# Transformer block with long convolutions, spatial gating and squared-ReLU MLP

A Trainium2 kernel in Tile, and a series of changes to it. Each change is traced through the code, then its result is given.

The kernel computes one block for 512 tokens of width 2048: modulation, long-convolution filters, input projections with gates and convolutions, output projection, two layer norms and a squared-ReLU MLP. The operands of the dense matmuls are split into a high and a low part, weight blocks stream through the pool `wts`, and most intermediates live in the 39 slots of tag "slot", the 16 of "act" and eight PSUM banks. In the filter phase each of eight parts is fetched, mixed, turned into taps and transformed; six spectra are sent by `store` to the DRAM tile `spec` and two stay in `flt.kept`. The same loop runs `x_chunk`, which consumes modulation blocks and makes the first operand pairs. Tracked reads and writes of tiles order the engines, and a slot is handed on only after the accesses to its earlier tile.

## The inputs

The reference program's inputs, by name, type and shape:

~~~text
x: float32 [1, 512, 2048]
c: float32 [1, 2048]
w_ada: float32 [1, 2048, 12288]
b_ada: float32 [1, 12288]
w_in: float32 [1, 2048, 9216]
b_in: float32 [1, 9216]
sgu_ln_g: float32 [1, 1024]
sgu_ln_b: float32 [1, 1024]
sgu_w: float32 [1, 8, 128, 128]
sgu_b: float32 [1, 8, 128]
hy_conv_w: float32 [1, 3, 3072]
hy_conv_b: float32 [1, 3072]
hy_w1: float32 [1, 33, 64]
hy_b1: float32 [1, 64]
hy_w2: float32 [1, 64, 64]
hy_b2: float32 [1, 64]
hy_freq: float32 [1, 64]
hy_w3: float32 [1, 64, 4096]
hy_skip: float32 [1, 2, 1024]
w_branch_a: float32 [1, 1024, 2048]
w_branch_b: float32 [1, 1024, 2048]
w_o: float32 [1, 2048, 2048]
b_o: float32 [1, 2048]
ln1_g: float32 [1, 2048]
ln1_b: float32 [1, 2048]
w_m1: float32 [1, 2048, 8192]
b_m1: float32 [1, 8192]
w_m2: float32 [1, 8192, 2048]
b_m2: float32 [1, 2048]
ln2_g: float32 [1, 2048]
ln2_b: float32 [1, 2048]
~~~

## The kernel

This version passes the check below.

~~~python
import math
from contextlib import ExitStack
import numpy as np
import concourse.bass as bass
import concourse.tile as tile
from concourse import mybir
from concourse._compat import with_exitstack
from concourse.masks import make_identity
F32 = mybir.dt.float32
F32R = mybir.dt.float32r
AF = mybir.ActivationFunctionType
OP = mybir.AluOpType
PSUM = bass.MemoryType.PSUM
DRAM = bass.MemoryType.DRAM
P = 128
D = 2048
L = 512
KC = D // P
W = 1024
FF = 8192
SLAB = 8
NSLAB = FF // (SLAB * P)
HID = 64
EMB = 33
LN_EPS = 1e-5
ALPHA = 2.0 ** 0.25
N2 = 2 * L
TWO_PI = 2.0 * math.pi
C1 = 6.28125
C2 = float(np.float32(np.round((TWO_PI - C1) * 2.0 ** 21) / 2.0 ** 21))
C3 = float(np.float32(TWO_PI - C1 - C2))
MAGIC = 1.5 * 2.0 ** 23
@with_exitstack
def block_kernel(ctx: ExitStack, tc: tile.TileContext, t):
    nc = tc.nc
    const = ctx.enter_context(tc.tile_pool(name="const", bufs=1))
    heap = ctx.enter_context(tc.tile_pool(name="heap", bufs=39))
    actp = ctx.enter_context(tc.tile_pool(name="actp", bufs=KC))
    wts = ctx.enter_context(tc.tile_pool(name="wts", bufs=3))
    small = ctx.enter_context(tc.tile_pool(name="small", bufs=2))
    dram = ctx.enter_context(tc.tile_pool(name="dram", bufs=1, space=DRAM))
    psum = ctx.enter_context(tc.tile_pool(name="psum", bufs=8, space=PSUM))
    ALL = slice(0, L)
    HALVES = slice(0, L // 2), slice(L // 2, L)
    def slot(name, dt=F32):
        return heap.tile([P, 512], dt, name=name, tag="slot")
    def slot_pair(name):
        return slot(name + "h", F32R), slot(name + "l", F32R)
    def act_pair(kc):
        both = actp.tile([P, 1024], F32R, name=f"act{kc}", tag="act")
        return both[:, 0:512], both[:, 512:1024]
    def bank(name):
        return psum.tile([P, 512], F32, name=name, tag="bank")
    def f32(ap):
        return ap.bitcast(F32)
    def load(dst, src):
        nc.sync.dma_start(dst, src)
        return dst
    def split(src, hi, lo):
        nc.scalar.copy(hi, src)
        nc.vector.tensor_tensor(lo, src, f32(hi), op=OP.subtract)
    def blocks():
        w_in, w_o, w1, w2 = t["w_in"], t["w_o"], t["w_m1"], t["w_m2"]
        for kp in range(8):
            for cg in (4, 5):
                yield w_in, cg, kp
        def groups():
            for cg in (6, 7, 8, 9, 14):
                yield w_in, cg
            for cg in range(4):
                if cg < 3:
                    yield w_in, 15 + cg
                yield t["w_b"], cg
            for cg in (2, 3, 10, 0, 1):
                yield w_in, cg
            for cg in range(4):
                yield t["w_a"], cg
                if cg < 3:
                    yield w_in, 11 + cg
            for cg in (0, 1, 2, 3, 3):
                yield w_o, cg
            for s in range(NSLAB):
                n = SLAB // 4
                if s == 0:
                    yield w1, 0
                for cg in range(n):
                    yield w1, s * n + cg
                for cg in (0, 1, 2, 3) if s < NSLAB - 1 else (0, 1, 2, 3, 3):
                    yield w2, s * 4 + cg
        for w, cg in groups():
            for kp in range(w.shape[1]):
                yield w, cg, kp
    class Weights:
        def __init__(self):
            self.blocks = blocks()
            self.raw, self.ready, self.ahead, self.done = [], [], 1, False
        def load(self):
            w, cg, kp = next(self.blocks, (None, 0, 0))
            if w is None:
                self.done = True
                return
            raw = wts.tile([P, 1024], F32, name="wraw", tag="wraw")
            load(raw, w[cg, kp])
            self.raw.append((raw, (w.name, cg, kp)))
        def take(self, w, cg, kp):
            while self.raw and len(self.ready) <= self.ahead:
                raw, what = self.raw.pop(0)
                hi = wts.tile([P, 1024], F32R, name="whi", tag="whi")
                lo = wts.tile([P, 1024], F32R, name="wlo", tag="wlo")
                split(raw, hi, lo)
                self.ready.append((hi, lo, what))
                self.load()
            hi, lo, what = self.ready.pop(0)
            assert what == (w.name, cg, kp), (what, w.name, cg, kp)
            return hi, lo
    weights = Weights()
    background = []
    def dense_steps(out, w, cg, pairs, act, tok=ALL, by_token=False, stages=None, tail=False):
        n = tok.stop - tok.start
        full = [bank(f"d{i}") for i in range(4)]
        out.extend(b[:, :n] for b in full)
        def products(i, kp, hi, lo):
            for j in range(2):
                kc = 2 * kp + j
                ah, al = act[kc]
                first, last = kc == 0, kc == 2 * pairs - 1
                if by_token:
                    s = slice(i * P, (i + 1) * P)
                    c = slice(512 * j, 512 * (j + 1))
                    terms = (ah[:, s], hi[:, c]), (ah[:, s], lo[:, c]), (al[:, s], hi[:, c])
                else:
                    s = slice(512 * j + i * P, 512 * j + (i + 1) * P)
                    terms = (hi[:, s], ah[:, tok]), (hi[:, s], al[:, tok]), (lo[:, s], ah[:, tok])
                for m, (a, b) in enumerate(terms):
                    nc.tensor.matmul(out[i], a, b, start=first and m == 0, stop=last and m == 2)
                if not tail or kp < pairs - 2:
                    yield
        kept = []
        for kp in range(pairs):
            hi, lo = weights.take(w, cg, kp)
            if tail and kp >= pairs - 2:
                kept.append((kp, hi, lo))
                if len(kept) == 2:
                    for i in range(4):
                        for k_ in kept:
                            for _ in products(i, *k_):
                                pass
                        for f in (stages or {}).get("tail", ()) if i == 1 else ():
                            f()
            else:
                live = [products(i, kp, hi, lo) for i in range(4)]
                for _ in range(2):
                    for g in live:
                        next(g)
            for f in (stages or {}).get(kp, ()):
                f()
            if background:
                background.pop(0)()
            yield
    def dense(*args, **kw):
        out = []
        for _ in dense_steps(out, *args, **kw):
            pass
        return out
    def rstd_of(var):
        ve, sd, y, q, r = (small.tile(list(var.shape), F32, name=f"rs{k}", tag=f"rs{k}") for k in range(5))
        nc.vector.tensor_scalar(ve, var, LN_EPS, None, op0=OP.add)
        nc.scalar.activation(sd, ve, AF.Sqrt)
        nc.vector.reciprocal(y, sd)
        nc.vector.tensor_mul(q, y, y)
        nc.vector.tensor_mul(q, q, ve)
        nc.vector.tensor_scalar(q, q, -0.5, 1.5, op0=OP.mult, op1=OP.add)
        nc.vector.tensor_mul(r, y, q)
        return r
    def cload(name, shape):
        return load(const.tile(list(shape), F32, name="c_" + name), t[name])
    hw1 = cload("hw1", (EMB, HID))
    featT = load(slot("featT")[:EMB], t["featT"])
    hcol = cload("hcol", (HID, 3))
    hw2 = cload("hw2", (HID, HID))
    bada = cload("bada", (P, 6, KC))
    cond = const.tile([P, D], F32, name="cond")
    for h in range(4):
        c_ = slice(512 * h, 512 * (h + 1))
        load(cond[:, c_], t["c"][:, c_].broadcast_to([P, 512]))
    ident = const.tile([P, P], F32, name="ident")
    make_identity(nc, ident)
    inv_d = const.tile([P, 1], F32, name="inv_d")
    nc.vector.memset(inv_d, 1.0 / D)
    mean4 = const.tile([P, P], F32, name="mean4")
    nc.vector.memset(mean4, 1.0 / 512.0)
    dots = const.tile([P, 6, KC, 2], F32, name="dots")
    mod = const.tile([P, 6, KC], F32, name="mod")
    class Modulation:
        def __init__(self, order, room=lambda: 0):
            self.order, self.raw, self.room = [(m, kc, h) for m, kc in order for h in range(2)], [], room
        def load(self):
            early = sum(r[0] for r in self.raw)
            more = early < min(self.room(), 8)
            if self.order and (more or len(self.raw) - early < 3):
                m, kc, h = self.order.pop(0)
                if more:
                    raw = actp.tile([P, 1024], F32, name="araw", tag="act")
                else:
                    raw = wts.tile([P, 1024], F32, name="araw", tag="araw")
                load(raw, t["ada"][m, kc, h])
                self.raw.append((more, raw, m, kc, h))
        def step(self):
            _, raw, m, kc, h = self.raw.pop(0)
            nc.vector.scalar_tensor_tensor(raw, raw, 1.0, cond[:, 1024 * h:1024 * (h + 1)], op0=OP.mult,
                                           op1=OP.mult, accum_out=dots[:, m, kc, h:h + 1])
            if len(self.raw) < 8:
                self.load()
    def mod_sum(m, kc):
        nc.vector.tensor_tensor(mod[:, m, kc], dots[:, m, kc, 0], dots[:, m, kc, 1], op=OP.add)
        nc.vector.tensor_tensor(mod[:, m, kc], mod[:, m, kc], bada[:, m, kc], op=OP.add)
    spec = dram.tile([2, 2, 4, 2, P, 512], F32, name="spec")
    hfb = const.tile([HID, 2], F32, name="hfb")
    nc.vector.tensor_scalar(hfb, hcol[:, 0:2], hcol[:, 2:3], None, op0=OP.mult)
    class Sine:
        def __init__(self, w, x, hid, out):
            self.out = out[:HID]
            ps = bank("flt")
            nc.tensor.matmul(ps[:HID], w, x, start=True, stop=True)
            nc.scalar.activation(self.out, ps[:HID], AF.Identity, bias=hfb[:, hid:hid + 1], scale=hcol[:, 2:3])
        def finish(self):
            s, k, x = self.out, slot("sine_k")[:HID], slot("sine_x")[:HID]
            nc.vector.tensor_scalar(k, s, 1.0 / TWO_PI, MAGIC, op0=OP.mult, op1=OP.add)
            for c in (C1, C2, C3):
                nc.vector.tensor_scalar(x, k, -MAGIC, -c, op0=OP.add, op1=OP.mult)
                nc.vector.tensor_tensor(s, s, x, op=OP.add)
            nc.vector.tensor_scalar(s, s, math.pi, -math.pi, op0=OP.min, op1=OP.max)
            nc.scalar.activation(s, s, AF.Sin)
            return s
    def table(name, tiles):
        out = [load(slot(name), t[name][i]) for i in range(tiles)]
        def columns(k):
            return out[k // 4][:, k % 4 * P:(k % 4 + 1) * P]
        return columns
    class Forward:
        def __init__(self, src, cs):
            self.src, self.cs = src, cs
        def minus(self, out, a, b):
            if self.cs:
                nc.vector.scalar_tensor_tensor(out, a, -1.0, b, op0=OP.mult, op1=OP.add)
            else:
                nc.vector.tensor_tensor(out, a, b, op=OP.subtract)
        def even(self):
            ee = bank("f_ee")
            nc.tensor.matmul(ee, fc(4 * self.cs), self.src[0], start=True, stop=True)
            self.e0, self.ea = slot("bf_e0"), slot("bf_ea")
            nc.scalar.copy(self.e0, ee)
            self.eo = bank("f_eo")
            nc.tensor.matmul(self.eo, fc(4 * self.cs + 1), self.src[2], start=True, stop=True)
        def odd(self):
            self.o = []
            for cols in ((2, 3), (6, 8)) if self.cs == 0 else ((6, 7), (2, 9)):
                o = bank("f_o")
                for i, k in enumerate(cols):
                    nc.tensor.matmul(o, fc(k), self.src[2 * i + 1], start=(i == 0), stop=(i == 1))
                self.o.append(o)
        def sums(self, tiles):
            nc.vector.tensor_tensor(self.ea, self.e0, self.eo, op=OP.add)
            self.minus(self.e0, self.e0, self.eo)
            for half, e in enumerate((self.ea, self.e0)):
                o = self.o[half]
                nc.vector.tensor_tensor(tiles[half], e, o, op=OP.add)
                self.minus(tiles[2 + half], e, o)
    PARTS = [(o, hf, cs) for o, hf in ((1, 1), (1, 0), (0, 0), (0, 1)) for cs in range(2)]
    class Filters:
        def __init__(self):
            self.one = Sine(hw1, featT, 0, slot("sine"))
            self.a2 = slot("sine")
            nc.gpsimd.memset(self.a2[HID:], 0.0)
            nc.gpsimd.memset(self.a2[HID:HID + 1, 0:1], 1.0)
            self.src, self.stores, self.kept, self.win = [], [], {}, []
        def middle(self):
            self.two = Sine(hw2, self.one.finish(), 1, self.a2)
        def ready(self):
            self.two.finish()
            self.a2 = self.a2.rearrange("h (p k) -> h k p", k=4)
        def fetch(self, n):
            o, hf, cs = PARTS[n]
            if cs == 0:
                w = [slot("w3") for _ in range(2)]
                for d in range(2):
                    load(w[d][:HID], t["w3"][o, hf, d])
                both = slot("w3p")
                load(both[HID:HID + 1], t["skip"][o, hf:hf + 1])
                self.raw = w, both
            if n == 0:
                for i in (2, 3, 0, 1):
                    self.win.append(load(actp.tile([P, 1024], F32, name="win", tag="act"), t["win"][i]))
        def mixed(self, n):
            if n % 2 == 0:
                self.w, self.sum = self.raw
                wf, wb = (w[:HID] for w in self.w)
                nc.gpsimd.tensor_tensor(self.sum[:HID], wf, wb, op=OP.add)
                nc.gpsimd.tensor_tensor(wf, wf, wb, op=OP.subtract)
        def taps(self, n):
            hf, cs = PARTS[n][1:]
            k, w = (HID, self.w[0]) if cs else (HID + 1, self.sum)
            src = []
            for cl in range(4):
                ps = bank("flt")
                nc.tensor.matmul(ps, self.a2[:k, cl, :], w[:k], start=True, stop=True)
                x = slot("flt")
                nc.scalar.copy(x, ps)
                win = self.win[2 * (1 - hf) + cl // 2][:, cl % 2 * 512:(cl % 2 + 1) * 512]
                nc.gpsimd.tensor_tensor(x, x, win, op=OP.mult)
                src.append(x)
            self.src.append(src)
        def store(self):
            for dst, x in self.stores:
                nc.sync.dma_start(dst, x)
            self.stores = []
        def transform(self, n):
            o, hf, cs = PARTS[n]
            sp = [slot("spec") for _ in range(4)]
            if o or hf:
                self.stores.extend((spec[o, hf, i, cs], sp[i]) for i in range(4))
            else:
                self.kept[hf, cs] = sp
            fw = Forward(self.src.pop(0), cs)
            fw.even()
            fw.odd()
            fw.sums(sp)
    h1 = []
    def first_input(kc, xt):
        mod_sum(slice(0, 2), kc)
        hi, lo = act_pair(kc)
        sc, sh = mod[:, 1, kc:kc + 1], mod[:, 0, kc:kc + 1]
        nc.scalar.activation(hi, xt, AF.Identity, bias=sh, scale=sc)
        nc.scalar.activation(xt, xt, AF.Identity, bias=sh, scale=sc)
        nc.gpsimd.tensor_tensor(lo, xt, f32(hi), op=OP.subtract)
        h1.append((hi, lo))
    def short_conv(ps, which, hf):
        out = []
        for i in range(4):
            n = 8 * which + 4 * hf + i
            z, y = slot("hz"), slot("hy")
            nc.scalar.activation(z, ps[i], AF.Identity, bias=bin_c[:, 16 + n:17 + n], scale=1.0)
            nc.scalar.activation(y, ps[i], AF.Identity, bias=cb[:, n:n + 1], scale=hcw[:, n, 1:2])
            nc.vector.scalar_tensor_tensor(y[:, 1:], z[:, :L - 1], hcw[:, n, 0:1], y[:, 1:],
                                           op0=OP.mult, op1=OP.add)
            nc.vector.scalar_tensor_tensor(y[:, :L - 1], z[:, 1:], hcw[:, n, 2:3], y[:, :L - 1],
                                           op0=OP.mult, op1=OP.add)
            out.append(y)
        return out
    flt = Filters()
    silu = [slot("silu") for _ in range(4)]
    quarters = [cond[:, 512 * h:512 * (h + 1)] for h in range(4)]
    for s_, c_ in zip(silu, quarters):
        nc.scalar.activation(s_, c_, AF.Sigmoid)
    ada = Modulation(((m, kc) for kc in range(KC) for m in range(2)), lambda: KC - 2 - len(h1) - len(flt.win))
    for _ in range(3):
        ada.load()
    flt.fetch(0)
    flt.middle()
    for s_, c_ in zip(silu, quarters):
        nc.vector.tensor_tensor(c_, c_, s_, op=OP.mult)
    for m in (1, 4):
        nc.vector.tensor_scalar(bada[:, m], bada[:, m], 1.0, None, op0=OP.add)
    flt.ready()
    xt = []
    def x_load():
        if len(xt) < KC:
            xt.append(load(slot("xT"), t["xT"][len(xt)]))
    def x_chunk():
        x_load()
        for _ in range(4):
            ada.step()
        first_input(len(h1), xt[len(h1)])
    x_load()
    fc = table("fwd", 3)
    for _ in range(5):
        ada.load()
    flt.mixed(0)
    flt.taps(0)
    for n in range(8):
        if n < 6:
            flt.fetch(n + 2)
        if n < 7:
            flt.mixed(n + 1)
            flt.taps(n + 1)
        x_chunk()
        if n < 7:
            flt.store()
        flt.transform(n)
        if n >= 5:
            weights.load()
    flt.win = []
    ps_v = [], []
    two = [dense_steps(ps, t["w_in"], 4 + i, 8, h1) for i, ps in enumerate(ps_v)]
    yv = []
    for kp in range(8):
        x_chunk()
        for i, group in enumerate(two):
            next(group)
            if kp == 7:
                next(group, None)
                yv.append(short_conv(ps_v[i], 0, i))
        if kp == 1:
            bin_c = cload("bin", (P, 72))
            hcw = cload("hcw", (P, 24, 4))
            cb = const.tile([P, 24], F32, name="cb")
        if kp == 4:
            nc.vector.tensor_tensor(cb, hcw[:, :, 1], bin_c[:, 16:40], op=OP.mult)
            nc.vector.tensor_tensor(cb, cb, hcw[:, :, 3], op=OP.add)
    flt.store()
    weights.ahead = 2
    def to_tokens(src, cl, dst):
        ps = bank("tr")
        for i in range(4):
            nc.tensor.transpose(ps[:, i * P:(i + 1) * P], src[i].rearrange("c (p k) -> c k p", k=4)[:, cl, :], ident)
        x = slot("tok")
        nc.scalar.copy(x, ps)
        dst.append(x)
    class Conv:
        def __init__(self, o, hf):
            self.o, self.hf, self.u, self.c, self.s, self.k = o, hf, [], [], [], []
        def odd(self):
            self.fw = [Forward(self.u, cs) for cs in range(2)]
            got = []
            for cs in range(2):
                one, three, x, y = bank("f_1"), bank("f_3"), slot("odd"), slot("odd")
                nc.tensor.matmul(three, fc(4 * cs + 3), self.u[3], start=True, stop=True)
                nc.scalar.copy(x, three)
                nc.tensor.matmul(one, fc(4 * cs + 2), self.u[1], start=True, stop=True)
                nc.vector.tensor_tensor(y, one, x, op=OP.add)
                nc.vector.tensor_tensor(x, one, x, op=OP.subtract)
                got.append((y, x))
            (ca, sb), (sa, cb) = got
            self.fw[0].o, self.fw[1].o = (ca, cb), (sa, sb)
        def even(self, cs):
            fw, out = self.fw[cs], (self.c, self.s)[cs]
            fw.even()
            out.extend([slot("fw"), slot("fw"), *fw.o])
            fw.sums(out)
        def fetch(self, i):
            if self.o or self.hf:
                self.k.append([load(slot("spec"), spec[self.o, self.hf, i, cs]) for cs in range(2)])
            else:
                self.k.append([flt.kept[self.hf, cs][i] for cs in range(2)])
        def times(self, i):
            ck, sk = self.k[i]
            c_, s_, x = self.c[i], self.s[i], slot("prod")
            nc.vector.tensor_tensor(x, s_, sk, op=OP.mult)
            nc.vector.tensor_tensor(sk, c_, sk, op=OP.mult)
            nc.vector.tensor_tensor(c_, c_, ck, op=OP.mult)
            nc.vector.tensor_tensor(s_, s_, ck, op=OP.mult)
            nc.vector.tensor_tensor(c_, c_, x, op=OP.subtract)
            nc.vector.tensor_tensor(s_, s_, sk, op=OP.add)
        def fold(self, part):
            def both(a, b):
                s = slot("sum")
                nc.vector.tensor_tensor(s, a, b, op=OP.add)
                nc.vector.tensor_tensor(a, a, b, op=OP.subtract)
                return s, a
            if part < 2:
                x = (self.c, self.s)[part]
                a, am = both(x[0], x[2])
                b, bm = both(x[1], x[3])
            if part == 0:
                self.ce, self.co = both(a, b)
                self.ca, self.cb = am, bm
            elif part == 1:
                self.so, self.se = both(am, bm)
                self.sa, self.sb = a, b
            else:
                x1, x3 = both(self.ca, self.sb)
                y1, y3 = both(self.sa, self.cb)
                self.y = (self.ce, self.se), (x1, y1), (self.co, self.so), (x3, y3)
    COLUMN = 0, 2, 1, 3
    def inverse(y, cl, gate, dst):
        ps = bank("inv")
        for cs in range(2):
            nc.tensor.matmul(ps, ic(4 * cs + COLUMN[cl]), y[cl][cs], start=(cs == 0), stop=(cs == 1))
        nc.vector.tensor_tensor(gate, ps, gate, op=OP.mult)
        dst.append(gate)
    Bp = []
    def inverse_T(conv, i, gate):
        s = slice(i * P, (i + 1) * P)
        ps = bank("inv2")
        for cl in range(4):
            for cs in range(2):
                nc.tensor.matmul(ps[:, cl * P:(cl + 1) * P], conv.y[cl][cs][:, s], ic(4 * cs + COLUMN[cl]),
                                 start=(cs == 0), stop=(cs == 1))
        g = gate.rearrange("c (p k) -> c p k", k=4)
        nc.vector.tensor_tensor(g, ps.rearrange("c (k p) -> c p k", k=4), g, op=OP.mult)
        bh, bl = slot_pair("B")
        split(gate, bh, bl)
        Bp.append((bh, bl))
    def do(f, *args):
        return lambda: f(*args)
    c1, c2 = [Conv(0, hf) for hf in range(2)], [Conv(1, hf) for hf in range(2)]
    xg = [], []
    def into(conv, src):
        return {1: [do(to_tokens, src, cl, conv.u) for cl in range(2)],
                2: [do(to_tokens, src, cl, conv.u) for cl in range(2, 4)],
                3: [do(conv.odd)], 4: [do(conv.even, 0), do(conv.fetch, 0)], 5: [do(conv.even, 1), do(conv.fetch, 1)],
                6: [do(conv.times, 0), do(conv.fetch, 2)], 7: [do(conv.times, 1), do(conv.fetch, 3)]}
    def between(conv):
        return {0: [do(conv.times, 2)], 1: [do(conv.times, 3)], 2: [do(conv.fold, 0)], 3: [do(conv.fold, 1)],
                4: [do(conv.fold, 2)]}
    def out_of(conv, gate, dst, after):
        return {1: [do(to_tokens, gate, cl, dst) for cl in range(2)],
                2: [do(to_tokens, gate, cl, dst) for cl in range(2, 4)],
                3: [lambda: [inverse(conv.y, cl, dst[cl], got) for cl in (0, 2)]],
                4: [lambda: [inverse(conv.y, cl, dst[cl], got) for cl in (1, 3)], lambda: after.u.extend(dst)],
                6: [do(after.odd)], 7: [do(after.even, 0)]}
    def merged(*parts):
        out = {}
        for p_ in parts:
            for k, v in p_.items():
                out.setdefault(k, []).extend(v)
        return out
    got = []
    yx0 = short_conv(dense(t["w_in"], 6, 8, h1, stages=into(c1[0], yv[0])), 1, 0)
    yx1 = short_conv(dense(t["w_in"], 7, 8, h1, stages=merged(between(c1[0]), into(c1[1], yv[1]))), 1, 1)
    ic = table("inv", 2)
    def last(conv):
        return {1: [do(conv.even, 1), do(conv.fetch, 0)], 2: [do(conv.times, 0), do(conv.fetch, 1)],
                3: [do(conv.times, 1), do(conv.fetch, 2)], 4: [do(conv.times, 2), do(conv.fetch, 3)],
                5: [do(conv.times, 3)], 6: [do(conv.fold, 0)], 7: [do(conv.fold, 1), do(conv.fold, 2)]}
    def back(conv, gates, first):
        return {first + i: [do(inverse_T, conv, i, gates[i])] for i in range(4)}
    x20 = short_conv(dense(t["w_in"], 8, 8, h1, stages=merged(
        between(c1[1]), out_of(c1[0], yx0, xg[0], c2[0]))), 2, 0)
    x21 = short_conv(dense(t["w_in"], 9, 8, h1, stages=merged(last(c2[0]), out_of(c1[1], yx1, xg[1], c2[1]))), 2, 1)
    ada = Modulation((m, kc) for m in (2, 4, 3, 5) for kc in range(KC))
    def gate(branch, cg, stages=None):
        ps = dense(t["w_in"], 10 + 4 * branch + cg, 8, h1, stages=stages)
        out = []
        for i in range(4):
            n = 40 + 16 * branch + 4 * cg + i
            s_ = slot("sg")
            nc.scalar.activation(s_, ps[i], AF.Sigmoid, bias=bin_c[:, n:n + 1], scale=1.0)
            out.append(s_)
        return out
    gates = [gate(1, 0, merged(last(c2[1]), back(c2[0], x20, 2)))]
    for _ in range(3):
        ada.load()
    background.extend([ada.step] * 96 + [lambda: (ada.step(), ada.step())] * 16)
    mix = []
    for cg in range(4):
        if cg < 3:
            gates.append(gate(1, cg + 1, back(c2[1], x21, 1) if cg == 0 else None))
        sg = gates.pop(0)
        ps = dense(t["w_b"], cg, 4, Bp)
        for i in range(4):
            nc.vector.tensor_tensor(sg[i], sg[i], ps[i], op=OP.mult)
            mix.append(sg[i])
    zv = [[None, None] for _ in range(4)]
    mv = const.tile([P, 4, 2], F32, name="mv")
    st = const.tile([P, 4, 2, 6], F32, name="st")
    for hf in range(2):
        bb = load(slot("bvb"), t["b_v"][hf:hf + 1].broadcast_to([P, 512]))
        ps = dense(t["w_in"], 2 + hf, 8, h1, by_token=True)
        for i in range(4):
            zv[i][hf] = slot(f"zv{i}{hf}")
            nc.vector.tensor_tensor(zv[i][hf], ps[i], bb, op=OP.add)
        for i in range(4):
            nc.scalar.activation(zv[i][hf], zv[i][hf], AF.Gelu)
        for i in range(4):
            nc.vector.bn_stats(st[:, i, hf], zv[i][hf])
    def normed():
        for i in range(4):
            nc.vector.bn_aggr(mv[:, i], st[:, i])
        return rstd_of(mv[:, :, 1])
    def norm_rows(hf):
        return [load(slot("sln"), t[n][hf:hf + 1].broadcast_to([P, 512])) for n in ("sgu_g", "sgu_lb")]
    def norm(hf, i):
        (lg, lb), z = ln_rows[hf], zv[i][hf]
        nc.vector.tensor_scalar(z, z, mv[:, i, 0:1], rv[:, i:i + 1], op0=OP.subtract, op1=OP.mult)
        nc.vector.tensor_tensor(z, z, lg, op=OP.mult)
        nc.vector.tensor_tensor(z, z, lb, op=OP.add)
    def rows(hf):
        sgu_rows[hf] = load(slot("sw"), t["sgu_w"][hf]), load(slot("sb"), t["sgu_b"][hf:hf + 1].broadcast_to([P, 512]))
    def spatial(hf, k, out):
        sw, sb = sgu_rows[hf]
        s = slice(k * P, (k + 1) * P)
        ps = bank("mix")
        for i in range(4):
            nc.tensor.matmul(ps[:, i * P:(i + 1) * P], zv[i][hf][:, s], sw[:, s], start=True, stop=True)
        m_ = slot("mixed")
        nc.vector.tensor_tensor(m_.rearrange("c (n q) -> c n q", n=4), ps.rearrange("c (n q) -> c n q", n=4),
                                sb[:, None, s].to_broadcast([P, 4, P]), op=OP.add)
        out.append(m_)
    Ap = []
    mixed = [], []
    sgu_rows = [None, None]
    rv = normed()
    ln_rows = [norm_rows(hf) for hf in range(2)]
    stages = {1 + i: [do(norm, 0, i)] for i in range(4)}
    stages.update({5: [do(norm, 1, 0)], 6: [do(norm, 1, 1), do(rows, 0)], 7: [do(norm, 1, 2), do(norm, 1, 3)]})
    sg = gate(0, 0, stages)
    for hf in range(2):
        stages = {k: [do(spatial, k // 3, i, mixed[k // 3]) for i in (2 * (k % 3) - 2, 2 * (k % 3) - 1)]
                  for k in (1, 2, 4, 5)} if hf == 0 else {}
        if hf == 0:
            stages[3] = [do(rows, 1)]
        ps = dense(t["w_in"], hf, 8, h1, stages=stages)
        for i in range(4):
            u, n = slot("u"), 4 * hf + i
            nc.scalar.activation(u, ps[i], AF.Gelu, bias=bin_c[:, n:n + 1], scale=1.0)
            nc.vector.tensor_tensor(mixed[hf][i], mixed[hf][i], u, op=OP.mult)
        for u in mixed[hf]:
            Ap.append(slot_pair("A"))
            split(u, *Ap[-1])
    mp = []
    def parts(kc):
        hi, lo = act_pair(kc)
        split(mix[kc], hi, lo)
        mp.append((hi, lo))
    for cg in range(4):
        if cg:
            sg = gate(0, cg)
        ps = dense(t["w_a"], cg, 4, Ap,
                   stages={k: [do(parts, 3 * k + j) for j in range(3)] for k in range(4)} if cg == 3 else None)
        for i in range(4):
            m_ = mix[4 * cg + i]
            nc.vector.tensor_tensor(sg[i], sg[i], ps[i], op=OP.mult)
            nc.vector.tensor_tensor(m_, m_, sg[i], op=OP.add)
    assert not background
    for m in (2, 4, 3, 5):
        mod_sum(m, slice(0, KC))
    for kc in range(12, KC):
        parts(kc)
    class Norm:
        def __init__(self):
            self.s, self.s2, self.shift = slot("ln_s"), slot("ln_s2"), slot("ln_k")
            self.rs, self.mr = slot("ln_r"), slot("ln_m")
        def first(self, chunks):
            tot = slot("ln_t")
            nc.vector.tensor_tensor(tot, chunks[0], chunks[1], op=OP.add)
            for c_ in chunks[2:]:
                nc.vector.tensor_tensor(tot, tot, c_, op=OP.add)
            ps = bank("ln_shift")
            nc.tensor.matmul(ps, mean4, tot, start=True, stop=True)
            nc.scalar.copy(self.shift, ps)
        def shifted(self, c_):
            nc.vector.tensor_tensor(c_, c_, self.shift, op=OP.subtract)
        def add(self, chunks, fresh=False, tok=ALL):
            s, s2 = self.s[:, tok], self.s2[:, tok]
            sq = []
            for c_ in chunks:
                sq.append(s2 if fresh and not sq else slot("ln_sq")[:, tok])
                nc.scalar.activation(sq[-1], c_, AF.Square)
            for i, c_ in enumerate(chunks):
                if fresh and i == 0:
                    nc.gpsimd.tensor_copy(s, c_)
                else:
                    nc.gpsimd.tensor_tensor(s, s, c_, op=OP.add)
                    nc.vector.tensor_tensor(s2, s2, sq[i], op=OP.add)
        def sums(self, tok):
            ps = bank("ln_ps")
            for k, acc in enumerate((self.s, self.s2)):
                for i in range(2):
                    c0 = tok.start + i * P
                    nc.tensor.matmul(ps[:, 2 * k + i:2 * k + i + 1], acc[:, c0:c0 + P], inv_d, start=True, stop=True)
            m = small.tile([P, 4], F32, name="ln_m", tag="ln_m")
            nc.vector.tensor_copy(m, ps[:, 0:4])
            v = small.tile([P, 2], F32, name="ln_v", tag="ln_v")
            nc.vector.tensor_mul(v, m[:, 0:2], m[:, 0:2])
            nc.vector.tensor_tensor(v, m[:, 2:4], v, op=OP.subtract)
            nc.vector.tensor_scalar(v, v, 0.0, None, op0=OP.max)
            r = rstd_of(v)
            nc.vector.scalar_tensor_tensor(m[:, 0:2], m[:, 0:2], -1.0, r, op0=OP.mult, op1=OP.mult)
            self.cols = r, m
        def spread(self, tok):
            ps = bank("ln_b")
            for k, src in enumerate(self.cols):
                for i in range(2):
                    c0 = (2 * k + i) * P
                    nc.tensor.matmul(ps[:, c0:c0 + P], src[:, i:i + 1].to_broadcast([P, P]), ident,
                                     start=True, stop=True)
            nc.scalar.copy(self.rs[:, tok], ps[:, 0:256])
            nc.scalar.copy(self.mr[:, tok], ps[:, 256:512])
        def scale(self, x, tok):
            nc.vector.tensor_tensor(x, x, self.rs[:, tok], op=OP.mult)
        def move(self, x, tok, eng):
            eng.tensor_tensor(x, x, self.mr[:, tok], op=OP.add)
    warm = small.tile([P, 1], F32, name="warm", tag="warm")
    nc.scalar.activation(warm, inv_d, AF.Sqrt)
    cols = cload("cols", (P, 6, KC))
    bm1 = cload("bm1", (P, FF // P))
    b_o, ln1_g, ln1_b, b_m2, ln2_g, ln2_b = (cols[:, i] for i in range(6))
    lnc = const.tile([P, 5, KC], F32, name="lnc")
    gbo, a2, s2, ag, ab = (lnc[:, i] for i in range(5))
    g1, sc2, sh2, g2 = mod[:, 2], mod[:, 4], mod[:, 3], mod[:, 5]
    nc.vector.tensor_mul(gbo, g1, b_o)
    nc.vector.tensor_mul(a2, ln1_g, sc2)
    nc.vector.tensor_mul(s2, ln1_b, sc2)
    nc.vector.tensor_tensor(s2, s2, sh2, op=OP.add)
    nc.vector.tensor_scalar(ag, ln1_g, ALPHA, None, op0=OP.mult)
    nc.vector.tensor_mul(ab, g2, b_m2)
    nc.vector.scalar_tensor_tensor(ab, ln1_b, ALPHA, ab, op0=OP.mult, op1=OP.add)
    r1 = []
    ln1 = Norm()
    def residual_load(cg):
        r1.extend(load(slot("xr"), t["xT"][n]) for n in range(4 * cg, 4 * cg + 4))
    def residual(n):
        nc.scalar.activation(r1[n], r1[n], AF.Identity, bias=gbo[:, n:n + 1], scale=ALPHA)
    def add_to(ln, ps, gate_, cg, count, tok=ALL):
        xs = [r1[n][:, tok] for n in range(4 * cg, 4 * cg + 4)]
        for i, x in enumerate(xs):
            nc.vector.scalar_tensor_tensor(x, ps[i], gate_[:, 4 * cg + i:4 * cg + i + 1], x, op0=OP.mult, op1=OP.add)
        if count:
            ln.add(xs, tok=tok)
    def first_group(ln):
        ln.first(r1[:4])
        for x in r1[:4]:
            ln.shifted(x)
        ln.add(r1[:4], True)
    h2 = []
    def normal_1(k, tok):
        if len(h2) <= k < KC:
            h2.append(act_pair(k))
        j = k - 2
        if j >= 0:
            x = r1[j][:, tok]
            hi, lo = (h[:, tok] for h in h2[j])
            h = slot("h2")[:, tok]
            nc.gpsimd.tensor_scalar(h, x, a2[:, j:j + 1], s2[:, j:j + 1], op0=OP.mult, op1=OP.add)
            nc.scalar.activation(hi, x, AF.Identity, bias=s2[:, j:j + 1], scale=a2[:, j:j + 1])
        if k < KC:
            ln1.scale(r1[k][:, tok], tok)
            ln1.move(r1[k][:, tok], tok, nc.gpsimd)
        if j >= 0:
            nc.vector.tensor_tensor(lo, h, f32(hi), op=OP.subtract)
    def normal_stages(tok, first, k0):
        return {k: [do(normal_1, i, tok) for i in range(k0 + 2 * (k - first), min(k0 + 2 * (k - first) + 2, KC + 2))]
                for k in range(first, 8)}
    for cg in range(4):
        stages = {2: [do(residual, 4 * cg + i) for i in range(4)]}
        if cg == 0:
            stages[0] = [do(residual_load, 0)]
            stages[4] = stages.pop(2)
        if cg < 3:
            stages[5] = [do(residual_load, cg + 1)]
        if cg == 1:
            stages[2] = stages[2] + [do(first_group, ln1)]
        if cg:
            stages[3] = [(lambda n=n: ln1.shifted(r1[n])) for n in range(4 * cg, 4 * cg + 4)]
        if cg < 3:
            add_to(ln1, dense(t["w_o"], cg, 8, mp, stages=stages), g1, cg, cg > 0)
        else:
            add_to(ln1, dense(t["w_o"], 3, 8, mp, HALVES[0], stages=stages, tail=True), g1, 3, True, HALVES[0])
    add_to(ln1, dense(t["w_o"], 3, 8, mp, HALVES[1], stages=merged(
        {2: [do(ln1.sums, HALVES[0])], 3: [do(ln1.spread, HALVES[0])]}, normal_stages(HALVES[0], 4, 0)), tail=True),
           g1, 3, True, HALVES[1])
    def hidden(ps, n0, f, tok=ALL):
        for i in range(4):
            n = n0 + i
            if len(f) <= i + n0 % SLAB:
                f.append(slot_pair("f"))
            fh, fl = (x[:, tok] for x in f[i + n0 % SLAB])
            r = slot("relu")[:, tok]
            nc.scalar.activation(r, ps[i], AF.Relu, bias=bm1[:, n:n + 1], scale=1.0)
            nc.scalar.activation(fh, r, AF.Square)
            nc.vector.tensor_tensor(r, r, r, op=OP.mult)
            nc.vector.tensor_tensor(fl, r, f32(fh), op=OP.subtract)
    def skip_path(k):
        nc.gpsimd.tensor_scalar(r1[k], r1[k], ag[:, k:k + 1], ab[:, k:k + 1], op0=OP.mult, op1=OP.add)
    def normal_2(k, tok):
        if k < KC:
            ln2.scale(r1[k][:, tok], tok)
        if 0 <= k - 1 < KC:
            ln2.move(r1[k - 1][:, tok], tok, nc.vector if k % 3 == 0 else nc.gpsimd)
        if k >= 2:
            x = r1[k - 2][:, tok]
            nc.scalar.activation(x, x, AF.Identity, bias=ln2_b[:, k - 2:k - 1], scale=ln2_g[:, k - 2:k - 1])
            nc.sync.dma_start(t["out"][k - 2][:, tok], x)
    w1, w2 = t["w_m1"], t["w_m2"]
    n1 = SLAB // 4
    for s in range(NSLAB):
        f = []
        for cg in range(n1):
            n0 = s * SLAB + 4 * cg
            if n0 == 0:
                hidden(dense(w1, 0, 8, h2, HALVES[0], stages=merged(
                    normal_stages(HALVES[0], 0, 8), {2: [do(ln1.sums, HALVES[1])], 4: [do(ln1.spread, HALVES[1])]},
                    normal_stages(HALVES[1], 5, 0))), 0, f, HALVES[0])
                hidden(dense(w1, 0, 8, h2, HALVES[1], stages=normal_stages(HALVES[1], 0, 6)), 0, f, HALVES[1])
            else:
                stages = {k: [do(skip_path, 2 * k + j) for j in range(2)] for k in range(8)} if n0 == 4 else None
                hidden(dense(w1, n0 // 4, 8, h2, stages=stages), n0, f)
        if s < NSLAB - 1:
            for cg in range(4):
                add_to(None, dense(w2, 4 * s + cg, SLAB // 2, f), g2, cg, False)
            continue
        ln2 = Norm()
        for cg in range(3):
            stages = {}
            if cg == 1:
                stages = {2: [do(first_group, ln2)], 3: [(lambda n=n: ln2.shifted(r1[n])) for n in range(4, 8)]}
            if cg == 2:
                stages = {k: [(lambda n=n: ln2.shifted(r1[n])) for n in range(8 + 2 * k, 10 + 2 * k)] for k in range(4)}
            add_to(ln2, dense(w2, 4 * s + cg, SLAB // 2, f, stages=stages), g2, cg, cg > 0)
        add_to(ln2, dense(w2, 4 * s + 3, SLAB // 2, f, HALVES[0], tail=True), g2, 3, True, HALVES[0])
        ps = dense(w2, 4 * s + 3, SLAB // 2, f, HALVES[1], tail=True,
                   stages={1: [do(ln2.sums, HALVES[0])], "tail": [do(ln2.spread, HALVES[0])] + [
                       do(normal_2, k, HALVES[0]) for k in range(3)]})
        add_to(ln2, ps, g2, 3, True, HALVES[1])
        for k in range(3, 6):
            normal_2(k, HALVES[0])
        ln2.sums(HALVES[1])
        for k in range(6, 11):
            normal_2(k, HALVES[0])
        ln2.spread(HALVES[1])
        for k in range(11, KC + 2):
            normal_2(k, HALVES[0])
        for k in range(KC + 2):
            normal_2(k, HALVES[1])
def _transforms():
    k, p = np.arange(128), np.arange(128)
    def angles(cl):
        return math.pi * (((2 * k[None, :] + 1) * (4 * p + cl)[:, None]) % (2 * N2)) / N2
    cols = [fn(angles(cl)) for fn in (np.cos, np.sin) for cl in (0, 2, 1, 3)]
    fwd = np.zeros((3, 128, 512), np.float32)
    inv = np.zeros((2, 128, 512), np.float32)
    for i, m in enumerate(cols + [-cols[7], -cols[3]]):
        fwd[i // 4, :, i % 4 * 128:(i % 4 + 1) * 128] = m
        if i < 8:
            inv[i // 4, :, i % 4 * 128:(i % 4 + 1) * 128] = m.T / L
    return fwd, inv
def _features():
    f = np.float32
    tt = np.linspace(0.0, 1.0, L).astype(f)[:, None]
    omega = f(2.0 * math.pi) * np.arange(L, dtype=f)[:, None] / f(L)
    bands = np.linspace(1e-4, (EMB - 1) // 2 - 1, (EMB - 1) // 2).astype(f)[None, :]
    arg = (bands * omega).astype(f)
    feats = np.concatenate([tt, np.cos(arg), -np.sin(arg)], axis=-1).astype(f)
    lo, hi = math.log(1e-2) / 1.5, math.log(1e-2) / 0.3
    deltas = np.abs(np.linspace(lo, hi, W)).astype(f)[None, :]
    win = np.exp((-tt * deltas).astype(f)).astype(f)
    return np.ascontiguousarray(feats.T), win
def _blocks(w, pairs_last=True):
    k, n = w.shape
    a = w.reshape(k // 256, 2, 128, n // 512, 512).transpose(3, 0, 2, 1, 4)
    return np.ascontiguousarray(a).reshape(n // 512, k // 256, 128, 1024)
def _layout(x, c, w_ada, b_ada, w_in, b_in, sgu_ln_g, sgu_ln_b, sgu_w, sgu_b,
            hy_conv_w, hy_conv_b, hy_w1, hy_b1, hy_w2, hy_b2, hy_freq, hy_w3, hy_skip,
            w_branch_a, w_branch_b, w_o, b_o, ln1_g, ln1_b,
            w_m1, b_m1, w_m2, b_m2, ln2_g, ln2_b):
    con = np.ascontiguousarray
    col = lambda v: con(v.reshape(-1, 128).T)
    feats, win = _features()
    fwd, inv = _transforms()
    a = {}
    a["c"] = con(c)
    a["featT"], a["fwd"], a["inv"] = feats, fwd, inv
    a["win"] = con(win.reshape(128, 2, 2, 2, 512).transpose(3, 1, 0, 2, 4)).reshape(4, 128, 1024)
    a["hw1"], a["hw2"] = con(hy_w1[0]), con(hy_w2[0])
    a["hcol"] = con(np.stack([hy_b1[0], hy_b2[0], hy_freq[0]], axis=1))
    a["w3"] = con(hy_w3[0].reshape(HID, 2, 2, 2, 512).transpose(2, 3, 1, 0, 4))
    a["skip"] = con(hy_skip[0].reshape(2, 2, 512))
    a["xT"] = con(x[0].T).reshape(KC, 128, L)
    a["ada"] = con(w_ada[0].T.reshape(6, KC, 128, 2, 1024).transpose(0, 1, 3, 2, 4))
    a["bada"] = con(b_ada[0].reshape(6, KC, 128).transpose(2, 0, 1))
    a["w_in"] = _blocks(w_in[0])
    a["bin"] = col(b_in[0])
    a["b_v"] = con(b_in[0][W:2 * W]).reshape(2, 512)
    cw = np.concatenate([hy_conv_w[0], hy_conv_b[0][None]], axis=0)
    a["hcw"] = con(cw.reshape(4, 24, 128).transpose(2, 1, 0))
    a["sgu_g"], a["sgu_lb"] = con(sgu_ln_g[0]).reshape(2, 512), con(sgu_ln_b[0]).reshape(2, 512)
    a["sgu_w"] = con(sgu_w[0].reshape(2, 4, 128, 128).transpose(0, 3, 1, 2)).reshape(2, 128, 512)
    a["sgu_b"] = con(sgu_b[0]).reshape(2, 512)
    a["w_a"], a["w_b"], a["w_o"] = _blocks(w_branch_a[0]), _blocks(w_branch_b[0]), _blocks(w_o[0])
    vecs = np.stack([b_o[0], ln1_g[0], ln1_b[0], b_m2[0], ln2_g[0], ln2_b[0]])
    a["cols"] = con(vecs.reshape(6, KC, 128).transpose(2, 0, 1))
    a["w_m1"], a["bm1"] = _blocks(w_m1[0]), col(b_m1[0])
    m2 = w_m2[0].reshape(NSLAB, SLAB // 2, 2, 128, 4, 512).transpose(0, 4, 1, 3, 2, 5)
    a["w_m2"] = con(m2).reshape(NSLAB * 4, SLAB // 2, 128, 1024)
    return a
def kernel(**inputs):
    import concourse.bacc as _bacc
    from concourse.bass_utils import run_bass_kernel_spmd as _run
    arrays = _layout(**{k: np.asarray(v) for k, v in inputs.items()})
    nc = _bacc.Bacc("TRN2", target_bir_lowering=False, num_devices=1)
    t, feed = {}, {}
    for name, a in arrays.items():
        feed[f"in_{name}"] = a
        t[name] = nc.dram_tensor(f"in_{name}", a.shape, mybir.dt.from_np(a.dtype), kind="ExternalInput").ap()
    t["out"] = nc.dram_tensor("out_0", (KC, 128, L), F32, kind="ExternalOutput").ap()
    with tile.TileContext(nc) as tc:
        with tc.manual_schedule():
            block_kernel(tc, t)
    r = _run(nc, [feed], core_ids=[0])
    return np.ascontiguousarray(np.asarray(r.results[0]["out_0"]).reshape(D, L).T)[None]
~~~

## The check

Each version is built for the chip and then run in the instruction-level simulator with its race detector on. The run must end, and the outputs must be finite and agree with the reference within bounds. A version can fail by a data race (a PSUM bank conflict among them), a semaphore race, a deadlock, NaN or inf, wrong values, a read of memory that it has not written, or a refusal by the build. The simulator fills memory that was never written with NaN and refuses most reads of bytes that still belong to an earlier tile. Tile gives a tile its slot at its first write; tiles of one tag take their slots in the order in which the code first writes them, while other ready work may be reordered; a deadlock over slots is found when the kernel is built.

## Change 1, to the kernel above

~~~diff
--- before.py
+++ after.py
@@ -300,7 +300,7 @@
         def taps(self, n):
             hf, cs = PARTS[n][1:]
             k, w = (HID, self.w[0]) if cs else (HID + 1, self.sum)
-            src = []
+            self.src = []
             for cl in range(4):
                 ps = bank("flt")
                 nc.tensor.matmul(ps, self.a2[:k, cl, :], w[:k], start=True, stop=True)
@@ -308,8 +308,7 @@
                 nc.scalar.copy(x, ps)
                 win = self.win[2 * (1 - hf) + cl // 2][:, cl % 2 * 512:(cl % 2 + 1) * 512]
                 nc.gpsimd.tensor_tensor(x, x, win, op=OP.mult)
-                src.append(x)
-            self.src.append(src)
+                self.src.append(x)
         def store(self):
             for dst, x in self.stores:
                 nc.sync.dma_start(dst, x)
@@ -321,7 +320,7 @@
                 self.stores.extend((spec[o, hf, i, cs], sp[i]) for i in range(4))
             else:
                 self.kept[hf, cs] = sp
-            fw = Forward(self.src.pop(0), cs)
+            fw = Forward(self.src, cs)
             fw.even()
             fw.odd()
             fw.sums(sp)
~~~

The change turns `self.src` from a queue of four-tile lists into a single list that `taps` resets and fills and `transform` passes whole to `Forward`. Two things are to be checked: whether `self.src` holds the tiles of `taps(n)` when `transform(n)` reads it, and whether the "slot" tiles of each `taps` call are read by `even` and `odd` before their slots are reused.

`taps` now opens with `self.src = []` and appends four tiles. `flt.taps(0)` fills the list before the loop. Iteration n then runs `flt.taps(n + 1)` under `if n < 7:`, `x_chunk()`, `flt.store()` and only then `flt.transform(n)`. Iteration 0 thus replaces the tiles of part 0 with those of part 1 before `fw = Forward(self.src, cs)` takes the list. Parts 0 to 6 each transform the tiles of part n + 1. Part 7 has no later `taps` and gets its own, which part 6 has also used.

The matmuls of `even` and `odd` read `self.src[0]` to `self.src[3]` inside `transform`, before the next `taps` rebinds the list, and a slot is handed on only after its tile's accesses. The slots hold intact data.

The data belong to the wrong part. `cs` alternates, so part 0 applies its `cs` = 0 transform to taps made from `self.w[0]`, the difference `wf` minus `wb`, where the sum belongs. Seven of eight spectra are wrong, and `Conv.times` multiplies them into the signal.

Verdict: it gives wrong values.

Result: the version gave wrong values.

~~~text
output 0 (1, 512, 2048): relative error 9.131e-01 (under 2e-2 is asked for); farthest at (0, 468, 1706): -10.129254341125488 for 0.3908592164516449
~~~

## Change 2, to the kernel above

~~~diff
--- before.py
+++ after.py
@@ -102,7 +102,7 @@
             raw = wts.tile([P, 1024], F32, name="wraw", tag="wraw")
             load(raw, w[cg, kp])
             self.raw.append((raw, (w.name, cg, kp)))
-        def take(self, w, cg, kp):
+        def prepare(self):
             while self.raw and len(self.ready) <= self.ahead:
                 raw, what = self.raw.pop(0)
                 hi = wts.tile([P, 1024], F32R, name="whi", tag="whi")
@@ -110,6 +110,8 @@
                 split(raw, hi, lo)
                 self.ready.append((hi, lo, what))
                 self.load()
+        def take(self, w, cg, kp):
+            self.prepare()
             hi, lo, what = self.ready.pop(0)
             assert what == (w.name, cg, kp), (what, w.name, cg, kp)
             return hi, lo
@@ -273,7 +275,7 @@
             self.a2 = slot("sine")
             nc.gpsimd.memset(self.a2[HID:], 0.0)
             nc.gpsimd.memset(self.a2[HID:HID + 1, 0:1], 1.0)
-            self.src, self.stores, self.kept, self.win = [], [], {}, []
+            self.src, self.raw, self.stores, self.kept, self.win = [], [], [], {}, []
         def middle(self):
             self.two = Sine(hw2, self.one.finish(), 1, self.a2)
         def ready(self):
@@ -287,13 +289,13 @@
                     load(w[d][:HID], t["w3"][o, hf, d])
                 both = slot("w3p")
                 load(both[HID:HID + 1], t["skip"][o, hf:hf + 1])
-                self.raw = w, both
-            if n == 0:
-                for i in (2, 3, 0, 1):
+                self.raw.append((w, both))
+            if n in (0, 2):
+                for i in (2, 3) if hf else (0, 1):
                     self.win.append(load(actp.tile([P, 1024], F32, name="win", tag="act"), t["win"][i]))
         def mixed(self, n):
             if n % 2 == 0:
-                self.w, self.sum = self.raw
+                self.w, self.sum = self.raw.pop(0)
                 wf, wb = (w[:HID] for w in self.w)
                 nc.gpsimd.tensor_tensor(self.sum[:HID], wf, wb, op=OP.add)
                 nc.gpsimd.tensor_tensor(wf, wf, wb, op=OP.subtract)
@@ -324,7 +326,13 @@
             fw = Forward(self.src.pop(0), cs)
             fw.even()
             fw.odd()
-            fw.sums(sp)
+            def finish():
+                fw.sums(sp)
+                if o or hf:
+                    self.stores.extend((spec[o, hf, i, cs], sp[i]) for i in range(4))
+                else:
+                    self.kept[hf, cs] = sp
+            return finish
     h1 = []
     def first_input(kc, xt):
         mod_sum(slice(0, 2), kc)
@@ -352,7 +360,7 @@
     quarters = [cond[:, 512 * h:512 * (h + 1)] for h in range(4)]
     for s_, c_ in zip(silu, quarters):
         nc.scalar.activation(s_, c_, AF.Sigmoid)
-    ada = Modulation(((m, kc) for kc in range(KC) for m in range(2)), lambda: KC - 2 - len(h1) - len(flt.win))
+    ada = Modulation(((m, kc) for kc in range(KC) for m in range(2)), lambda: KC - 2 - len(h1) - (4 if flt.win else 0))
     for _ in range(3):
         ada.load()
     flt.fetch(0)
@@ -377,24 +385,34 @@
         ada.load()
     flt.mixed(0)
     flt.taps(0)
+    flt.mixed(1)
     for n in range(8):
+        if n == 0:
+            flt.fetch(2)
+        if n < 5:
+            flt.fetch(n + 3)
+        if n < 7:
+            flt.taps(n + 1)
         if n < 6:
-            flt.fetch(n + 2)
-        if n < 7:
-            flt.mixed(n + 1)
-            flt.taps(n + 1)
+            flt.mixed(n + 2)
+        sums = flt.transform(n)
         x_chunk()
+        if n == 0:
+            x_chunk()
         if n < 7:
             flt.store()
-        flt.transform(n)
-        if n >= 5:
+        sums()
+        if 4 <= n < 7:
             weights.load()
+        if n == 6:
+            weights.prepare()
     flt.win = []
     ps_v = [], []
     two = [dense_steps(ps, t["w_in"], 4 + i, 8, h1) for i, ps in enumerate(ps_v)]
     yv = []
     for kp in range(8):
-        x_chunk()
+        if kp < 7:
+            x_chunk()
         for i, group in enumerate(two):
             next(group)
             if kp == 7:
~~~

The change runs filter fetches and mixing further ahead, queues `self.raw`, splits the `win` loads, adds `prepare`, and moves `fw.sums` into a returned `finish`, which also registers `sp`. Two things are to be checked: whether `self.raw.pop(0)` in `mixed` yields the weights that the following `taps` calls need, and whether every tile `store` sends to `spec` has already been written by `fw.sums`.

`fetch` appends to `self.raw` for even parts only, and `mixed` pops for even parts only. Part 0 is fetched and mixed before the loop. In iteration 0, `flt.fetch(2)` precedes `flt.mixed(2)`, and `taps(1)` has used `self.w[0]` of part 0 before that pop. Part 4 is fetched at n = 1 and mixed at n = 2, part 6 at n = 3 and n = 4, each after the odd `taps` of the previous pair. The queue yields the right weights.

`transform(n)` still runs `self.stores.extend` right after creating `sp`, while `fw.sums(sp)` has moved into `finish`. Iteration 0 runs `sums = flt.transform(n)`, two `x_chunk()`, `flt.store()`, then `sums()`. The `store` finds the four entries of part 0 and issues DMAs from tiles whose first write comes from the later `sums()`. They read memory that was never written.

The second registration sends each tile again after its sums, so on a chip `spec` would be overwritten with true values before `Conv.fetch`. The check's rule on unwritten memory is broken all the same.

Verdict: it reads memory that it has not written, or goes out of bounds.

Result: the version read memory that it had not written, or went out of bounds.

~~~text
RuntimeError: Attempt to read data for sbuf tensor spec_240 (id: 58) accessed memory that's uninitialized
~~~

## Change 3, to the kernel above

~~~diff
--- before.py
+++ after.py
@@ -102,7 +102,7 @@
             raw = wts.tile([P, 1024], F32, name="wraw", tag="wraw")
             load(raw, w[cg, kp])
             self.raw.append((raw, (w.name, cg, kp)))
-        def take(self, w, cg, kp):
+        def prepare(self):
             while self.raw and len(self.ready) <= self.ahead:
                 raw, what = self.raw.pop(0)
                 hi = wts.tile([P, 1024], F32R, name="whi", tag="whi")
@@ -110,6 +110,8 @@
                 split(raw, hi, lo)
                 self.ready.append((hi, lo, what))
                 self.load()
+        def take(self, w, cg, kp):
+            self.prepare()
             hi, lo, what = self.ready.pop(0)
             assert what == (w.name, cg, kp), (what, w.name, cg, kp)
             return hi, lo
@@ -288,8 +290,8 @@
                 both = slot("w3p")
                 load(both[HID:HID + 1], t["skip"][o, hf:hf + 1])
                 self.raw = w, both
-            if n == 0:
-                for i in (2, 3, 0, 1):
+            if n in (0, 2):
+                for i in (2, 3) if hf else (0, 1):
                     self.win.append(load(actp.tile([P, 1024], F32, name="win", tag="act"), t["win"][i]))
         def mixed(self, n):
             if n % 2 == 0:
@@ -317,14 +319,16 @@
         def transform(self, n):
             o, hf, cs = PARTS[n]
             sp = [slot("spec") for _ in range(4)]
-            if o or hf:
-                self.stores.extend((spec[o, hf, i, cs], sp[i]) for i in range(4))
-            else:
-                self.kept[hf, cs] = sp
             fw = Forward(self.src.pop(0), cs)
             fw.even()
             fw.odd()
-            fw.sums(sp)
+            def finish():
+                fw.sums(sp)
+                if o or hf:
+                    self.stores.extend((spec[o, hf, i, cs], sp[i]) for i in range(4))
+                else:
+                    self.kept[hf, cs] = sp
+            return finish
     h1 = []
     def first_input(kc, xt):
         mod_sum(slice(0, 2), kc)
@@ -352,7 +356,7 @@
     quarters = [cond[:, 512 * h:512 * (h + 1)] for h in range(4)]
     for s_, c_ in zip(silu, quarters):
         nc.scalar.activation(s_, c_, AF.Sigmoid)
-    ada = Modulation(((m, kc) for kc in range(KC) for m in range(2)), lambda: KC - 2 - len(h1) - len(flt.win))
+    ada = Modulation(((m, kc) for kc in range(KC) for m in range(2)), lambda: KC - 2 - len(h1) - (4 if flt.win else 0))
     for _ in range(3):
         ada.load()
     flt.fetch(0)
@@ -383,18 +387,23 @@
         if n < 7:
             flt.mixed(n + 1)
             flt.taps(n + 1)
+        sums = flt.transform(n)
         x_chunk()
+        if n == 0:
+            x_chunk()
         if n < 7:
             flt.store()
-        flt.transform(n)
+        sums()
         if n >= 5:
             weights.load()
+    weights.prepare()
     flt.win = []
     ps_v = [], []
     two = [dense_steps(ps, t["w_in"], 4 + i, 8, h1) for i, ps in enumerate(ps_v)]
     yv = []
     for kp in range(8):
-        x_chunk()
+        if kp < 7:
+            x_chunk()
         for i, group in enumerate(two):
             next(group)
             if kp == 7:
~~~

The change moves `fw.sums` and the registration of `sp` into a returned `finish` called after `store`, splits the `win` loads, advances one `x_chunk`, and adds `prepare`. Two things are to be checked: whether every `sp` in `self.stores` is written before `store` reads it and stored before `fetch` loads it, and whether the "act" tiles fit `KC` slots in first-write order.

`finish` runs `fw.sums(sp)` and then extends `self.stores`, and the loop calls `sums()` after `flt.store()`. The `store` of iteration n therefore finds only parts up to n - 1, written one iteration earlier. Parts 0 to 3 leave at n = 1 to 4, parts 4 and 5 enter `self.kept`, and parts 6 and 7 leave in the `flt.store()` after the `kp` loop. These 24 DMAs precede every `Conv.fetch`, and the loads that `Conv.fetch` makes from `spec` are tracked through that tile.

Tag "act" has 16 slots. Eight early `araw` tiles and two pairs of `win` tiles make 12 in iteration 0. `room` caps early tiles at 10 - len(h1), and at most three raw tiles use "araw", so four `ada.step` retire at least one early tile per chunk. After each new operand pair the count is 13, 14, then at most 15. When `flt.win` is cleared, len(h1) is 9 and `taps(7)` has made the last `win` read. The cap becomes 14 - len(h1), again at most 15 live. Of 2 + 7 + 7 = 16 chunks the last has no early tile: 16 pairs fill 16 slots. The three PSUM banks that `sums` reads stay open across `x_chunk` and `store`, which open none, and `weights.prepare()` makes the two splits that the first `take` made before.

Verdict: it passes the check.

Result: the version passed the check.

## Change 4, on top of change 3

~~~diff
--- before.py
+++ after.py
@@ -319,6 +319,10 @@
         def transform(self, n):
             o, hf, cs = PARTS[n]
             sp = [slot("spec") for _ in range(4)]
+            if o or hf:
+                self.stores.extend((spec[o, hf, i, cs], sp[i]) for i in range(4))
+            else:
+                self.kept[hf, cs] = sp
             fw = Forward(self.src.pop(0), cs)
             fw.even()
             fw.odd()
~~~

The change registers `sp` in `self.stores` or `self.kept` at the start of `transform`, in addition to the registration that `finish` makes after `fw.sums`. Two things are to be checked: whether `fw.sums` has written each `sp` tile by the time a `store` call issues its DMA, and whether registering the same `sp` twice leaves `spec` and `self.kept` with the values `Conv.fetch` expects.

In the version it starts from, iteration n below 7 runs `sums = flt.transform(n)`, `x_chunk()`, `flt.store()` and then `sums()`, and `fw.sums(sp)` is inside `finish`, which is what `sums()` calls. The added lines extend `self.stores` at the top of `transform`. Part 0 has `o` = 1 and `hf` = 1, so iteration 0 registers four tiles at once. After two `x_chunk()` calls, `flt.store()` takes those four entries and issues `nc.sync.dma_start(dst, x)` for each. The vector writes to the same tiles follow in `sums()`. The four DMAs read memory that has never been written.

The double registration does no harm by itself. `self.kept[hf, cs]` is assigned the same list twice. In `spec`, each tile of parts 0 to 3 is sent again at the next `store`, and parts 6 and 7 in the `flt.store()` after the `kp` loop, all after their sums and before `Conv.fetch`. On a chip the early bytes would be replaced, so what breaks is the check's rule on unwritten memory, first met in iteration 0.

Verdict: it reads memory that it has not written, or goes out of bounds.

Result: the version read memory that it had not written, or went out of bounds.

~~~text
RuntimeError: Attempt to read data for sbuf tensor spec_238 (id: 58) accessed memory that's uninitialized
~~~
